# A change to a kernel

A Trainium2 kernel in raw Bass. Each change is traced through the code before it is run; then its result is given, and at the end why.

## The inputs

From the reference program:

~~~python
D_MODEL = 1024
BATCH = 1
SEQ = 128
DEPTH = 2
DEC_BATCH = 1
DEC_SEQ = 256
PAST_LEN = 128
GRID_W = 64
RW_HEADS = 4
RW_N = 64
RW_W = RW_HEADS * RW_N
RW_LORA_W = 64
RW_LORA_A = 64
RW_LORA_G = 128
RW_DIR = RW_LORA_W + RW_LORA_A + RW_LORA_G
RW_IN = 3 * RW_W + 2 * RW_DIR
RW_GN_EPS = 64e-5
GLA_HEADS = 4
GLA_DK = 32
GLA_DV = 64
GLA_QK = GLA_HEADS * GLA_DK
GLA_W = GLA_HEADS * GLA_DV
GLA_LORA = 16
GLA_DIR = GLA_LORA + GLA_W
GLA_IN = 2 * GLA_QK + GLA_W + 2 * GLA_DIR
GLA_TAU = 16.0
GLA_CHUNK = 64
DIFF_HEADS = 4
DIFF_D = 64
DIFF_W = DIFF_HEADS * 2 * DIFF_D
DIFF_IN = 3 * DIFF_W
Q_BLOCK = 128
ROPE_BASE = 10000.0
MIX_W = RW_W + GLA_W + DIFF_W
IN_W = RW_IN + GLA_IN + DIFF_IN
D_FF = 2816
N_MOD = 9
LN_EPS = 1e-5
NORM_EPS = 1e-6
ALPHA = (2 * DEPTH) ** 0.25
BETA = (8 * DEPTH) ** -0.25
F32 = jnp.float32
kernel_name = 'hybrid_rwkv7_gla_diffattn_dit_step'
~~~

The reference program's inputs, by name, type and shape:

~~~text
x_prompt: float32 [1, 128, 1024]
x_sample: float32 [1, 256, 1024]
state_rwkv: float32 [1, 2, 2, 4, 64, 64]
state_gla: float32 [1, 2, 2, 4, 32, 64]
cache_diff_k: float32 [1, 2, 128, 4, 128]
cache_diff_v: float32 [1, 2, 128, 4, 128]
c: float32 [1, 1024]
c_ctx: float32 [1024]
w_ada: float32 [2, 1024, 9216]
b_ada: float32 [2, 9216]
ln_g: float32 [2, 3, 1024]
ln_b: float32 [2, 3, 1024]
ffn_w_gate: float32 [2, 2, 1024, 2816]
ffn_w_up: float32 [2, 2, 1024, 2816]
ffn_w_down: float32 [2, 2, 2816, 1024]
w_in: float32 [2, 1024, 3872]
w_out: float32 [2, 1024, 1024]
rw_mu: float32 [2, 2, 1280]
rw_k_k: float32 [2, 256]
rw_k_a: float32 [2, 256]
rw_w0: float32 [2, 2, 256]
rw_w_up: float32 [2, 2, 64, 256]
rw_a0: float32 [2, 2, 256]
rw_a_up: float32 [2, 2, 64, 256]
rw_g_up: float32 [2, 2, 128, 256]
rw_r_k: float32 [2, 2, 4, 64]
rw_gn_g: float32 [2, 2, 256]
rw_gn_b: float32 [2, 2, 256]
gla_a_up: float32 [2, 2, 16, 128]
gla_a_b: float32 [2, 2, 128]
gla_gn_g: float32 [2, 64]
diff_lam: float32 [2, 4, 64]
diff_gn_g: float32 [2, 128]
~~~

## The kernel

This version passes the check below. Parts that the changes do not touch are left out, as marked.

~~~python
import math
from contextlib import ExitStack
import numpy as np
import concourse.bass as bass
from concourse import mybir
F32 = mybir.dt.float32
I32 = mybir.dt.int32
FR = mybir.dt.float32r
ALU = mybir.AluOpType
ACT = mybir.ActivationFunctionType
AX = mybir.AxisListType.X
P = 128
# ... lines 13 to 47 left out
CHW = 2048
RING = 6
N_ADA = 12
# ... lines 51 to 62 left out
N_CHUNKS = N_ADA + 2 * N_FFN + N_FEAT + N_TOKM + N_OUT
ADA_SLOTS = 2
HALVES = 2 * N_ADA
EARLY_HALVES = 4
def project_stream():
# ... lines 68 to 73 left out
    for c in range(N_TOKM):
        out.append(("tokm", c))
        if q < N_ADA:
# ... lines 77 to 168 left out
        self.eng, self.sem, self.n = eng, sem, 0
# ... lines 170 to 179 left out
        self.row, self.rounded_row, self.at, self.top = row, rounded_row, 0, 0
# ... lines 181 to 188 left out
def trunk_kernel(nc, x_in, c_in, consts, weights, w_ad, par_in, ln_in, row_in, bgate_in, rw_state_in, gla_state_in,
                 kc_in, vc_in, first_ada, ada_in, b_first, y_out, rw_out, gla_out, k_out, v_out, dumps=None):
    with ExitStack() as ctx:
# ... lines 192 to 194 left out
        def sem(name, lasting=False):
            s = ctx.enter_context(nc.semaphore(name))
            if not lasting:
                every.append(s)
            return s
# ... lines 200 to 248 left out
        put.at = h_mark
# ... lines 250 to 254 left out
        ada_ring = put(ADA_SLOTS * CHW).rearrange("p (s n) -> p s n", s=ADA_SLOTS)
        mod_row = put(3 * DM)
        cache_mark = put.at
        put.at = h_mark
        res_tmp = put(GROUPS * DM).rearrange("p (g n) -> p g n", g=GROUPS)
        put.at = ffn_mark
# ... lines 261 to 274 left out
        put.at = att_mark
# ... lines 276 to 280 left out
        put.at = cache_mark
        kc = put(HEADS * PAST).rearrange("p (h t) -> p h t", h=HEADS)
        vc = put(DIFF_W)
        put.at = diff_mark
# ... lines 285 to 290 left out
        put.at = diff_mark
# ... lines 292 to 303 left out
        put.at = 0
# ... lines 305 to 307 left out
        put.at = mixer_mark
# ... lines 309 to 321 left out
        put.at = 0
# ... lines 323 to 327 left out
        put.at = unit_mark
        m4 = put(3 * heads_all).rearrange("p (q g d h n) -> p q g d h n", q=3, g=GROUPS, d=2, h=HEADS)
        rsb = by_head()
        put.at = unit_mark
# ... lines 332 to 335 left out
        put.at = 0
        xz = put(2 * heads_all).rearrange("p (s g d h n) -> p s g d h n", s=2, g=GROUPS, d=2, h=HEADS)
        assert put.at <= ffn_mark
        put.at = 0
        mt = put(heads_all).rearrange("p (g c d i n) -> p g c d i n", g=GROUPS, c=2, d=2, i=2)
        kr_tok = by_head()
        put.at = ffn_mark + 2 * WPAD
        am = by_head()
        off = by_head()
        assert put.at <= ffn_mark + 10 * WPAD
        put.at = ffn_mark + 2 * WPAD
        be_tok = by_head()
        kh_tok = by_head()
        put.at = kr_mark
        qt = put(heads_all).rearrange("p (g c d i n) -> p g c d i n", g=GROUPS, c=2, d=2, i=2)
        assert put.at <= kr_mark + 4 * WPAD
        put.at = be_mark
        nu = by_head()
        nw = by_head()
        assert put.at <= unit_mark
        put.at = unit_mark + 3 * heads_all
        zz = put(heads_all).rearrange("p (g c d i n) -> p g c d i n", g=GROUPS, c=2, d=2, i=2)
        spare = lnrow[:, :, :].rearrange("p s n -> p (s n)")
        wsb = spare[:, 0:heads_all].rearrange("p (g n) -> p g n", g=GROUPS)
        state_in = spare[:, 0:2 * 4 * P].rearrange("p (d n m) -> p d n m", d=2, n=4)
        state_sum = spare[:, 1024:1024 + 4 * P].rearrange("p (s d m) -> p s d m", s=2, d=2)
        put.at = kr_mark
        mixT_lo = put.rounded(KT * TOK).rearrange("p (k t) -> p k t", k=KT)
        assert put.at <= be_mark
        put.at = be_mark
        out_w_hi.append(put.rounded(UNIT))
        ggate = put(1536).rearrange("p (d g n) -> p d g n", d=2, g=GROUPS)
        assert put.at <= unit_mark
        put.at = 0
        mixT = put(KT * TOK).rearrange("p (k t) -> p k t", k=KT)
        mixT_hi = put.rounded(KT * TOK).rearrange("p (k t) -> p k t", k=KT)
        assert put.at <= ffn_mark + 10 * WPAD
        proj_w_hi = lnrow_r[:, :, :]
        neg_lam = small[:, 0:1]
        lam4 = small[:, 1:5]
        c0 = small[:, 8:18]
        ka1 = small[:, 18:20]
        att_max = small[:, 20:24].rearrange("p (b c) -> p b c", b=2)
        att_r = small[:, 24:28].rearrange("p (b c) -> p b c", b=2)
        att_sum = small[:, 28:52].rearrange("p (u c) -> p u c", c=2)
        diff_ss = small[:, 52:64]
        gla_ss = small[:, 64:88]
        gn_mean = small[:, 88:112]
        gn_var = small[:, 112:136]
        bonus = small[:, 136:160]
        first_bias = small[:, 160:176]
        ln_mv = small[:, 177:183].rearrange("p (g n) -> p g n", g=GROUPS)
        ln_r = small[:, 183:192].rearrange("p (g n) -> p g n", g=GROUPS)
        diff_gn = lnrow[:, 1, 0:P]
        eps_col = small[:, 176:177]
        arrived = [sem(f"arrived{s}") for s in range(RING)]
        used = sem("used")
        x_loaded = sem("x_loaded", True)
        y_stored = sem("y_stored", True)
        c_loaded = sem("c_loaded", True)
        silu_ready = sem("silu_ready", True)
        first_bias_loaded = sem("first_bias_loaded", True)
        par_loaded = sem("par_loaded", True)
        lnrow_loaded = sem("lnrow_loaded", True)
        gate_bias_loaded = sem("gate_bias_loaded", True)
        rows_clear = sem("rows_clear")
        meeting = sem("meeting")
        mods_done = sem("mods_done")
        cond_sum = sem("cond_sum")
# ... lines 405 to 411 stand in the diff
        gate_wide = sem("gate_wide")
        gate_ready = sem("gate_ready")
        acc_done = sem("acc_done")
        acc_read = sem("acc_read")
        stats_ready = sem("stats_ready")
        std_ready = sem("std_ready")
        rstd_ready = sem("rstd_ready")
        normed = sem("normed")
        scaled = sem("scaled")
        x_ready = sem("x_ready")
        x_last_ready = sem("x_last_ready")
        turned = sem("turned")
        turn_even = sem("turn_even")
        turn_odd = sem("turn_odd")
        h_rounded = sem("h_rounded")
        h_ready = sem("h_ready")
        w_rounded = sem("w_rounded")
        w_ready = sem("w_ready")
        act_rounded = sem("act_rounded")
        act_split = sem("act_split")
        mix_rounded = sem("mix_rounded")
        mix_split = sem("mix_split")
        tokm_half = sem("tokm_half")
        out_mm = sem("out_mm")
        gate_mm = sem("gate_mm")
        up_mm = sem("up_mm")
        silu_done = sem("silu_done")
        act_ready = sem("act_ready")
        c0_ready = sem("c0_ready")
        feat_mm = sem("feat_mm")
        feat_out = sem("feat_out")
        tokm_mm = sem("tokm_mm")
        tokm_out = sem("tokm_out")
        stored = sem("stored")
        rope_mm = sem("rope_mm")
        rope_done = sem("rope_done")
        scores_mm = sem("scores_mm")
        max_ready = sem("max_ready")
        exp_done = sem("exp_done")
        weights_ready = sem("weights_ready")
        weights_turned = sem("weights_turned")
        weightsT_ready = sem("weightsT_ready")
        att_mm = sem("att_mm")
        att_out = sem("att_out")
        att_var = sem("att_var")
        att_std = sem("att_std")
        lam_dots = sem("lam_dots")
        lam_exp = sem("lam_exp")
        gla_log_mm = sem("gla_log_mm")
        gla_cleared = sem("gla_cleared")
        gla_log_read = sem("gla_log_read")
        gla_log_abs = sem("gla_log_abs")
        gla_b_ready = sem("gla_b_ready")
        gla_dist = sem("gla_dist")
        gla_exp = sem("gla_exp")
        gla_scaled = sem("gla_scaled")
        gla_att_mm = sem("gla_att_mm")
        gla_att_read = sem("gla_att_read")
        gla_last = sem("gla_last")
        gla_last_exp = sem("gla_last_exp")
        gla_keys = sem("gla_keys")
        gla_keys_mm = sem("gla_keys_mm")
        gla_keysT = sem("gla_keysT")
        gla_out_mm = sem("gla_out_mm")
        gla_out_read = sem("gla_out_read")
        gla_state_mm = sem("gla_state_mm")
# ... lines 478 to 579 left out
        def row_base(j):
            return (0, HALVES, HALVES + 8)[j]
        def products_base(j):
            return (0, HALVES, HALVES + N_ADA)[j]
# ... lines 584 to 600 left out
        def modulation_rows(pe):
# ... lines 602 to 605 left out
            for i in range(16):
                if i % 4 == 0:
                    pe.wait_ge(mod_row_ready, i // 4 + 1)
# ... lines 609 to 614 left out
        def modulation_copies(sc):
            for b in range(4):
                sc.wait_ge(mod_row_mm, b + 1)
                sc.activation(mod_row[:, b * 512:b * 512 + 512], ps[b][:, :], ACT.Copy).then_inc(mod_row_ready, 1)
# ... lines 619 to 631 left out
        def clear(sems):
            for q in sems:
                nc.gpsimd.sem_clear(q)
            nc.all_engine_barrier()
        with nc.Block() as block:
            @block.sync
            def _(sp):
                for n in range(N_ADA):
                    if n >= RING:
                        sp.wait_ge(used, n - RING + 1)
                    sp.dma_start(ring[:, n % RING, :], first_ada[n]).then_inc(arrived[n % RING], 16)
            @block.tensor
            def _(pe):
                pe.wait_ge(silu_ready, 1)
                modulation_rows(pe)
                gate_rows(pe)
            @block.scalar
            def _(sc):
                sc.wait_ge(rows_clear, 1)
                sc.dma_start(silu_c[:, 0:16].rearrange("p (k c) -> p k c", k=KT), c_in).then_inc(c_loaded, 16)
                sc.wait_ge(c_loaded, 16)
                sc.activation(silu_c[:, 0:16], silu_c[:, 0:16], ACT.Silu).then_inc(silu_ready, 1)
                sc.dma_start(const[:, :], consts).then_inc(x_loaded, 16)
                sc.dma_start(x[:, :, :], x_in).then_inc(x_loaded, 16)
                modulation_copies(sc)
            @block.vector
            def _(ve):
                ve.memset(eps_col[:, :], LN_EPS)
                ve.wait_ge(first_bias_loaded, 16)
                modulation_sums(ve, 1, ps[6][:, 0:32], first_bias)
                gate_sums(ve)
            @block.gpsimd
            def _(po):
                po.memset(silu_c[:, :], 0.0).then_inc(rows_clear, 1)
                po.memset(gate_row[:, :], 0.0).then_inc(rows_clear, 1)
                po.wait_ge(rows_clear, 2)
                po.dma_start(gate_row[0:2, :], bgate_in[0, :, 0, :]).then_inc(gate_bias_loaded, 16)
                po.dma_start(first_bias, b_first).then_inc(first_bias_loaded, 16)
        clear([*arrived, used, mod_row_mm, mod_row_ready, mods_done, cond_sum, cond_ready, gate_row_ready, rows_clear])
        def layer(l, last):
            with nc.Block() as block:
                @block.sync
                def _(sp):
                    chunks = N_CHUNKS
                    rounds = chunks // RING
                    def load(n, slot):
                        sp.dma_start(ring[:, slot, :], weights[l, n]).then_inc(arrived[slot], 16)
                    for s in range(RING):
                        load(s, s)
                    with sp.Fori(1, rounds) as r:
                        for s in range(RING):
                            sp.wait_ge(used, r * RING + (s - RING + 1))
                            load(r * RING + s, s)
                    for n in range(rounds * RING, chunks):
                        sp.wait_ge(used, n - RING + 1)
                        load(n, n % RING)
                    if last:
                        for g in range(GROUPS):
                            if g < 2:
                                sp.wait_ge(x_ready, 2 * (NMIX - 1) + g + 1)
                            else:
                                sp.wait_ge(x_last_ready, NMIX)
                            sp.dma_start(y_out[:, g, :], x[:, g, :]).then_inc(y_stored, 16)
                        sp.wait_ge(y_stored, 16 * GROUPS)
                @block.tensor
                def _(pe):
# ... lines 698 to 704 stand in the diff
                            mm = pe.matmul(bank[rows_at, lo:lo + P], silu_c[:, 2 * (k % 2):2 * (k % 2) + 32],
                                           w[:, k, P * (i % 2):P * (i % 2) + P], start=(k % 2 == 0), stop=(k % 2 == 1),
                                           skip_group_check=True)
                        mm.then_inc(mod_row_mm, 1)
                    def turn_row(part, to, i):
                        return pe.matmul(to[:, 2 * i:2 * i + 2], part, sel[:, :, 0], start=True, stop=True,
                                         skip_group_check=True)
                    def spread_gate(j):
                        if j > 0:
                            pe.wait_ge(gate_row_ready, j)
                        pe.wait_ge(turn_even, 4 * j + 4)
                        for c in range(2):
                            for n in range(2):
                                pe.matmul(ps[4 + 2 * c + n][:, :], sel[:, c, :], gate_row[:, n * 512:n * 512 + 512],
                                          start=True, stop=True).then_inc(gate_wide, 1)
                    def turn_x(j):
                        for k in range(KT):
                            bank = ps[7] if k % 2 == 0 else ps[1]
                            if k >= 2:
                                pe.wait_ge(turn_even if k % 2 == 0 else turn_odd, 4 * j + k // 2)
                            for g in range(GROUPS):
                                if k == 0 and j > 0:
                                    if g < 2:
                                        pe.wait_ge(x_ready, 2 * (j - 1) + g + 1)
                                    else:
                                        pe.wait_ge(x_last_ready, j)
                                mm = pe.transpose(bank[:, g * P:g * P + P], x[:, g, k * P:k * P + P], ident)
                            mm.then_inc(turned, 1)
                    def three(out, ws, hs, start, stop, first_inc=None):
                        (w_h, w_l), (h_h, h_l) = ws, hs
                        mm = pe.matmul(out, w_h, h_h, start=start, stop=False, skip_group_check=True)
                        if first_inc is not None:
                            mm.then_inc(first_inc, 1)
                        pe.matmul(out, w_h, h_l, start=False, stop=False, skip_group_check=True)
                        return pe.matmul(out, w_l, h_h, start=False, stop=stop, skip_group_check=True)
                    def feed_forward(j, rides):
                        name = f"ffn{j}"
                        i0, rows0 = FT * (j // 2), row_base(j)
                        def unit(u):
                            pe.wait_ge(w_ready, UNITS[name] + u + 1)
                            return w_hi[:, u % HI_FFN, :], low_unit(name, u), used if u % 2 == 0 and u > 0 else None
                        def widen(bank, u, done, fresh=False):
                            hi, lo, free = unit(u)
                            for k in range(KT):
                                if fresh:
                                    pe.wait_ge(h_ready, KT * j + k + 1)
                                c = slice(k * P, k * P + P)
                                mm = three(bank[:, 0:TOK], (hi[:, c], lo[:, c]), (h_hi[:, k, :], h_lo[:, k, :]), k == 0,
                                           k == KT - 1, free if k == 0 else None)
                            mm.then_inc(done, 1)
                        def tile_up(f):
                            u = 0 if f == 0 else 3 * f - 1
                            if i0 + f > 0:
                                pe.wait_ge(silu_done, i0 + f)
                            if rides and f >= 2:
                                pe.wait_ge(mod_row_ready, rows0 + f + EARLY_HALVES - 2)
                                half_row(j, f + EARLY_HALVES - 2, ps[0], TOK)
                            widen(ps[0], u, gate_mm, fresh=(f == 0))
                            if rides and f == 1:
                                for i in range(EARLY_HALVES):
                                    half_row(j, i, ps[2 + i // 2], P * (i % 2))
                            if i0 + f > 0:
                                pe.wait_ge(act_ready, i0 + f)
                            if rides and f >= 2:
                                if f == 2:
                                    for i in range(EARLY_HALVES):
# ... lines 771 to 777 left out
                        def tile_down(f):
# ... lines 779 to 781 left out
                            if rides and first:
                                pe.wait_ge(mod_row_ready, rows0 + EARLY_HALVES)
# ... lines 784 to 806 left out
                    def project():
                        def row_part(q):
# ... lines 809 to 813 left out
                            if q in (2, 3, 4, 5, 6, 7):
                                pe.wait_ge(mod_row_ready, rows0 + q - 1)
                            elif q == 8:
                                pe.wait_ge(mod_row_ready, rows0 + 7)
# ... lines 818 to 828 left out
                        def turn_part(q):
                            pe.wait_ge(mod_row_ready, rows0 + q + 1)
# ... lines 831 to 836 left out
                        rows0 = row_base(1)
# ... lines 838 to 1255 left out
                        pe.wait_ge(z_out, 6)
                        pe.wait_ge(inner_out, 3)
                        pe.wait_ge(state_ready, 10)
                        outer((7, 5), 1)
                        outer((4, 0), 2)
                    def rwkv_gates():
                        for d in range(2):
                            for g in range(GROUPS):
                                t = slice(pcol(g), pcol(g) + P)
                                pe.matmul(ps[1 + 3 * d + g][:, 0:256], psh[:, d, t], g_up[:, d, :], start=True,
                                          stop=True).then_inc(gates_mm, 1)
                    def mix_out():
                        def turn(n):
                            k = OUT_ORDER[n]
                            if n >= 2:
                                pe.wait_ge(mix_read, n - 1)
                            elif n == 1:
                                pe.wait_ge(gates_out, 1)
                            for g in range(GROUPS):
                                mm = pe.transpose(ps[n % 2][:, g * P:g * P + P], mixed[:, g, k * P:k * P + P], ident)
                            mm.then_inc(mix_turned, 1)
                        for n in range(6):
                            turn(n)
                        for n in range(KT):
                            k = OUT_ORDER[n]
                            if n == 5:
                                pe.wait_ge(heads_out, 1)
                                turn(6)
                                turn(7)
                            pe.wait_ge(w_ready, UNITS["out"] + n + 1)
                            pe.wait_ge(mix_split, n + 1)
                            hi, lo = out_w_hi[n % HI_OUT], low_unit("out", n)
                            for g in range(GROUPS):
                                t = slice(g * P, g * P + P)
                                for h in range(2):
                                    c = slice(h * 512, h * 512 + 512)
                                    mm = three(ps[2 + 2 * g + h][:, :], (mixT_hi[:, k, t], mixT_lo[:, k, t]),
                                               (hi[:, c], lo[:, c]), n == 0, n == KT - 1,
                                               used if n % 2 == 0 and n > 0 and g == 0 and h == 0 else None)
                            if n < KT - 1:
                                mm.then_inc(out_mm, 1)
                        mm.then_inc(acc_done, 1)
                        pe.drain().then_inc(used, 1)
                    meet = Meeting(pe)
                    turn_x(0)
                    feed_forward(0, True)
                    pe.wait_ge(par_loaded, 16 * LAYER_DMAS * l + 16 * LAYER_DMAS)
                    turn_x(1)
                    project()
                    meet()
                    attention()
                    meet()
                    gla()
                    rwkv()
                    meet()
                    rwkv_units()
                    meet()
                    rwkv_gates()
                    mix_out()
                    turn_x(2)
                    feed_forward(2, not last)
                @block.scalar
                def _(sc):
                    own = Line(sc, line_s)
                    def round_unit(stretch, u, place):
                        n = PLACE[stretch, u // 2]
# ... lines 1322 to 1330 stand in the diff
                                sc.wait_ge(gate_wide, 4 * j + 2 * c + n + 1)
                                sc.activation(gate[:, c, n * 512:n * 512 + 512], ps[4 + 2 * c + n][:, :], ACT.Copy,
                                              scale=1.0 if j == 1 else 0.5).then_inc(gate_ready, 1)
                    def turn_x(j):
                        full = mix_h_full if j == 1 else h_full
                        if j > 0:
                            sc.wait_ge(cond_ready, j)
                        if j == 2:
                            for u in range(2):
                                round_unit(f"ffn{j}", u, w_hi[:, u, :])
                        for k in range(1, KT, 2):
                            sc.wait_ge(turned, KT * j + k + 1)
                            sc.activation(full[:, k, 0:P], ps[1][:, 0:P], ACT.Identity, bias=cond[:, k, 0:1],
                                          scale=cond[:, 8 + k, 0:1])
                            sc.activation(full[:, k, P:TOK], ps[1][:, P:TOK], ACT.Identity, bias=cond[:, k, 1:2],
                                          scale=cond[:, 8 + k, 1:2]).then_inc(turn_odd, 1)
                        if j == 0:
                            for u in range(2):
                                round_unit(f"ffn{j}", u, w_hi[:, u, :])
                        for k in range(KT):
                            if k % 2 == 0:
                                sc.wait_ge(turn_even, 4 * j + k // 2 + 1)
                            else:
                                sc.wait_ge(turn_odd, 4 * j + k // 2 + 1)
                            sc.activation(h_hi[:, k, :], full[:, k, :], ACT.Copy).then_inc(h_rounded, 1)
                    def feed_forward(j, rides):
                        name = f"ffn{j}"
                        i0 = FT * (j // 2)
                        def silu(f):
                            sc.wait_ge(gate_mm, i0 + f + 1)
                            if i0 + f > 0:
                                sc.wait_ge(act_ready, i0 + f)
                            sc.activation(sgt[:, f % 2, :], ps[0][:, 0:TOK], ACT.Silu).then_inc(silu_done, 1)
# ... lines 1364 to 1374 stand in the diff
                        gates(j)
                        for f in range(1, FT):
                            silu(f)
                            if rides:
                                if f == 1:
                                    sc.wait_ge(mod_row_mm, products_base(j) + EARLY_HALVES)
                                    for i in range(EARLY_HALVES):
                                        keep_row(i, ps[2 + i // 2], P * (i % 2))
                                else:
                                    keep_row(f + EARLY_HALVES - 2, ps[0], TOK)
                            for u in range(3 * f + 2, 3 * f + (5 if f < FT - 1 else 3)):
                                round_unit(name, u, w_hi[:, u % HI_FFN, :])
                    def norm(j):
                        def root(g):
                            sc.wait_ge(stats_ready, GROUPS * j + g + 1)
                            sc.activation(ln_r[:, g, 0:1], ln_mv[:, g, 1:2], ACT.Sqrt,
                                          bias=eps_col[:, 0:1]).then_inc(std_ready, 1)
                        def normalise(g):
                            sc.wait_ge(rstd_ready, GROUPS * j + g + 1)
                            sc.activation(x[:, g, :], x[:, g, :], ACT.Identity, bias=ln_r[:, g, 2:3],
                                          scale=ln_r[:, g, 1:2]).then_inc(normed, 1)
                        root(0)
                        root(1)
                        normalise(0)
                        root(2)
                        normalise(1)
                        normalise(2)
                    def project():
                        def round_feat(f):
                            if f >= HI_PROJ:
                                sc.wait_ge(feat_mm, f - HI_PROJ + 2)
                            round_unit("feat", f, proj_w_hi[:, f % HI_PROJ, :])
                        def round_tokm(m):
                            if m < HI_PROJ:
                                sc.wait_ge(feat_mm, 2 * N_FEAT - HI_PROJ + m + 2)
                            else:
                                q, part, end = tokm_place(m - HI_PROJ)
                                if end:
                                    sc.wait_ge(tokm_mm, GROUPS * q + GROUPS)
                                else:
                                    sc.wait_ge(tokm_half, m - HI_PROJ - q + 1)
                            round_unit("tokm", m, proj_w_hi[:, m % HI_PROJ, :])
                        round_feat(0)
                        round_feat(1)
                        sc.wait_ge(feat_mm, 1)
                        sc.activation(adT[0:64, :], ps[0][0:64, 0:TOK], ACT.Copy).then_inc(feat_out, 1)
                        gates(1)
                        def keep_part(q):
                            sc.wait_ge(mod_row_mm, products_base(1) + q + 1)
                            if q >= 2:
                                sc.wait_ge(part_turned, q - 1)
                            sc.activation(mod_part[:, q % 2, :], ps[4 + 2 * (q % 2)][:, 0:256],
                                          ACT.Copy).then_inc(mod_row_ready, 1)
                        for i in range(2 * N_FEAT):
                            sc.wait_ge(feat_mm, i + 2)
                            if i + 2 < 2 * N_FEAT:
                                round_feat(i + 2)
                            else:
                                round_tokm(i + 2 - 2 * N_FEAT)
                            bank = ps[(i + 1) % 4]
                            if i < 10:
                                sc.activation(praw[:, i, 1:1 + P], bank[:, 0:P], ACT.Copy)
                                out = praw[:, i, pcol(1):pcol(1) + LAT]
                                src, scale = bank[:, P:TOK], 1.0
                            elif i < 12:
                                out, src, scale = (qg, bank[:, 0:TOK], GLA_DK ** -0.5) if i == 10 else (kg, bank[:, 0:TOK], 1.0)
# ... lines 1441 to 1652 left out
                def _(ve):
# ... lines 1654 to 1678 left out
                    def feed_forward(j, rides):
                        name = f"ffn{j}"
                        i0, rows0 = FT * (j // 2), row_base(j)
                        def product(f):
# ... lines 1683 to 1685 left out
                            if rides and f == 16:
# ... lines 1687 to 1700 left out
                        if rides:
                            ve.wait_ge(mod_row_ready, rows0 + HALVES)
# ... lines 1703 to 2077 left out
                        own.link(ve.tensor_reduce(gn_mean, y, AX, ALU.add))
                        own.link(ve.tensor_scalar(gn_mean, gn_mean, 1.0 / 64, None, ALU.mult))
                        own.link(ve.tensor_tensor(y, y, gn_mean.unsqueeze(2).to_broadcast(heads), ALU.subtract))
                        own.link(ve.tensor_tensor(t, y, y, ALU.mult))
                        own.link(ve.tensor_reduce(gn_var, t, AX, ALU.add))
                        ve.tensor_scalar(gn_var, gn_var, 1.0 / 64, RW_GN_EPS, ALU.mult, ALU.add).then_inc(rw_var, 1)
                        weight(0)
                        low(0)
                        low(1)
                        weight(1)
                        for n in range(2, 6):
                            low(n)
                        for d in range(2):
                            own.step(ve.tensor_tensor(
                                gtmp2[:, d, :, :].rearrange("p g (h n) -> p (g h) n", h=HEADS),
                                vt[:, :, :].rearrange("p g (h n) -> p (g h) n", h=HEADS),
                                bonus[:, 12 * d:12 * d + 12].unsqueeze(2).to_broadcast([P, 12, 64]), ALU.mult))
                        ve.wait_ge(rw_std, 1)
                        own.link(ve.reciprocal(gn_var, gn_var))
                        own.link(ve.tensor_tensor(y, y, gn_var.unsqueeze(2).to_broadcast(heads), ALU.mult))
                        weight(2)
                        for d in range(2):
                            wide = [P, GROUPS, 256]
                            gain = row("gn_g")[:, 256 * d:256 * d + 256].unsqueeze(1).to_broadcast(wide)
                            shift = row("gn_b")[:, 256 * d:256 * d + 256].unsqueeze(1).to_broadcast(wide)
                            own.link(ve.tensor_tensor(yall[:, d, :, :], yall[:, d, :, :], gain, ALU.mult))
                            own.link(ve.tensor_tensor(yall[:, d, :, :], yall[:, d, :, :], shift, ALU.add))
                        weight(3)
                        own.link(ve.tensor_tensor(yall[:, :, :, :], yall[:, :, :, :], gtmp2[:, :, :, :], ALU.add))
                        ve.wait_ge(gates_out, 1)
                        own.link(ve.tensor_tensor(yall[:, :, :, :], yall[:, :, :, :], ggate[:, :, :, :], ALU.mult))
                        weight(4)
                        ve.tensor_tensor(mixed[:, :, 0:256], yall[:, 0, :, :], yall[:, 1, :, :],
                                         ALU.add).then_inc(heads_out, 1)
                        weight(5)
                        for n in range(6, KT):
                            low(n)
                            weight(n)
                    meet = Meeting(ve)
                    turn_x(0)
                    ve.wait_ge(par_loaded, 16 * LAYER_DMAS * l + 16 * LAYER_DMAS)
                    feed_forward(0, True)
                    norm(0)
                    turn_x(1)
                    project()
                    meet()
                    attention()
                    meet()
                    gla()
                    rwkv()
                    meet()
                    rwkv_units()
                    meet()
                    mix_out()
                    norm(1)
                    turn_x(2)
                    feed_forward(2, not last)
                    norm(2)
                @block.gpsimd
                def _(po):
                    def norm(j):
                        for g in range(2):
                            po.wait_ge(scaled, GROUPS * j + g + 1)
                            po.tensor_tensor(x[:, g, :], x[:, g, :], lnrow[:, 1, :], ALU.add).then_inc(x_ready, 1)
                        if j == 1:
# ... lines 2143 to 2148 stand in the diff
                        po.wait_ge(rows_clear, j + 1)
                        bias = bgate_in[l, :, j + 1, :] if j < NMIX - 1 else bgate_in[l + 1, :, 0, :]
                        po.dma_start(gate_row[0:2, :], bias).then_inc(gate_bias_loaded, 16)
                    def rwkv():
                        po.memset(st[:, :, 0, :], 0.0)
                        for d in range(2):
                            po.wait_ge(rates_ready, d + 1)
                            po.wait_ge(kk_ready, 1)
                            po.tensor_tensor(be[:, d, :, WIN], sa[:, :, WIN], kk[:, :, WIN], ALU.mult).then_inc(rate_kk, 1)
                            po.wait_ge(keys_ready, d + 1)
                            if d == 1:
                                po.wait_ge(bonus_mm, 1)
                            po.tensor_tensor(rkd[:, :, WIN], psh[:, 2:4, WIN], kn[:, :, WIN], ALU.mult).then_inc(bonus_in, 1)
                    def rwkv_units():
                        wide = [P, 2, HEADS, CHUNK]
                        for v in range(1, RW_LEVELS):
                            for g in range(GROUPS):
                                if v == 1:
                                    po.wait_ge(xz_first, g + 1)
                                    for s in range(2):
                                        half = xz[:, s, g, :, :, :].rearrange("p d h n -> p (d h) n")
                                        po.tensor_tensor(half, half, ident64.unsqueeze(1).to_broadcast([P, 2 * HEADS, CHUNK]),
                                                         ALU.add).then_inc(xz_ready, 1)
                                else:
                                    po.wait_ge(lx_mm, GROUPS * (v - 2) + g + 1)
                                po.tensor_tensor(off[:, g, :, :, :], am[:, g, :, :, :],
                                                 rw_halves[:, :, v - 1, :].unsqueeze(2).to_broadcast(wide),
                                                 ALU.mult).then_inc(off_ready, 1)
                    po.dma_start(par[:, :], par_in[l]).then_inc(par_loaded, 16)
                    po.dma_start(wad[:, :, :], w_ad[l]).then_inc(par_loaded, 16)
                    po.dma_start(rows[:, :], row_in[l].partition_broadcast(P)).then_inc(par_loaded, 16)
                    po.dma_start(kc, kc_in[l]).then_inc(par_loaded, 16)
# ... lines 2181 to 2187 stand in the diff
                    meet()
                    po.memset(g_att[:, :, :, :], 0.0).then_inc(gla_cleared, 1)
                    po.dma_start(g_st[:, :, 1, :], gla_state_in[l]).then_inc(gla_loaded, 16)
                    po.wait_ge(gla_out_read, 2 * GROUPS)
                    po.dma_start(st[:, :, 1, :], rw_state_in[l]).then_inc(rw_loaded, 16)
                    rwkv()
                    meet()
                    rwkv_units()
                    meet()
# ... lines 2197 to 2203 stand in the diff
        with nc.Fori(0, DEPTH - 1) as l:
            layer(l, False)
        layer(DEPTH - 1, True)
def kernel(**inputs):
    import concourse.bacc as _bacc
    from concourse.bass_utils import run_bass_kernel_spmd as _run
    a = {k: np.asarray(v) for k, v in inputs.items()}
    L = DEPTH
    def cols(w):
        n = w.shape[2] // 256
        return w.reshape(L, KT, P, n, 256).transpose(0, 3, 2, 1, 4).reshape(L, n, P, CHW)
    def ffn(f):
        g, u = (a[w][:, f].reshape(L, KT, P, FT, P).transpose(0, 3, 2, 1, 4).reshape(L, FT, P, UNIT)
                for w in ("ffn_w_gate", "ffn_w_up"))
        d = a["ffn_w_down"][:, f].reshape(L, FT, P, UNIT)
        order = [g[:, 0], u[:, 0]]
        for t in range(1, FT):
            order += [g[:, t], u[:, t], d[:, t - 1]]
        order.append(d[:, FT - 1])
        return np.stack([np.concatenate(order[i:i + 2], 2) for i in range(0, FFN_UNITS, 2)], 1)
    def tiles_(w):
        n = w.shape[2] // 256
        return w.reshape(L, KT, P, n, 2, P).transpose(0, 3, 2, 4, 1, 5).reshape(L, n, P, CHW)
    def rows_(w):
        n = w.shape[1] // 256
        return w.reshape(L, n, 2, P, DM).transpose(0, 1, 3, 2, 4).reshape(L, n, P, CHW)
    ada = cols(a["w_ada"]).reshape(L, NMIX, N_ADA, P, CHW)
    w_in = a["w_in"]
    gl, df = RW_IN, RW_IN + GLA_IN
    feat = tiles_(np.concatenate([w_in[:, :, 0:RW_IN + 2 * GLA_QK], w_in[:, :, df:df + 2 * DIFF_W]], 2))
    g0 = gl + 2 * GLA_QK + GLA_W
    half = GLA_LORA + GLA_W
    wide = np.stack([w_in[:, :, df + 2 * DIFF_W:],
                     np.concatenate([w_in[:, :, g0 + GLA_LORA:g0 + half],
                                     w_in[:, :, g0 + half + GLA_LORA:g0 + 2 * half]], 2)], 1)
    wide = wide.reshape(L, 2, 2, KT // 2, P, 512).transpose(0, 1, 2, 4, 3, 5).reshape(L, 4, P, CHW)
    tokm = np.concatenate([wide, cols(w_in[:, :, gl + 2 * GLA_QK:g0])], 1)
    w_out = rows_(a["w_out"].reshape(L, KT, P, DM)[:, list(OUT_ORDER)].reshape(L, DM, DM))
    mixing = {"feat": feat, "tokm": tokm, "ada2": ada[:, 2]}
    mixing = np.stack([mixing[name][:, c] for name, c in STREAM], 1)
    weights = np.concatenate([ffn(0), mixing, w_out, ffn(1)], 1)
    rides = np.stack([ada[:, 1], np.roll(ada[:, 0], -1, axis=0)], 1)
    assert weights.shape[1] == N_CHUNKS
    weights = np.ascontiguousarray(weights)
    ad = np.zeros((L, DM, 64), np.float32)
    for d in range(2):
        ad[:, :, 32 * d:32 * d + GLA_LORA] = w_in[:, :, g0 + d * half:g0 + d * half + GLA_LORA]
    ad = ad.reshape(L, KT, P, 64).transpose(0, 2, 1, 3)
    par = np.zeros((L, P, N_PAR), np.float32)
    def tiles(v, n):
        return np.moveaxis(v.reshape(L, -1, P), 2, 1)
    up = par[:, :, PAR["rw_up"]].reshape(L, P, 2, 256)
    up[:, 0:64] = a["rw_w_up"].transpose(0, 2, 1, 3)
    up[:, 64:128] = a["rw_a_up"].transpose(0, 2, 1, 3)
    par[:, :, PAR["rw_up"]] = up.reshape(L, P, 512)
    par[:, :, PAR["g_up"]] = a["rw_g_up"].transpose(0, 2, 1, 3).reshape(L, P, 512)
    for d in range(2):
        par[:, 32 * d:32 * d + GLA_LORA, PAR["gla_up"]] = a["gla_a_up"][:, d]
    b_ada = a["b_ada"].reshape(L, NMIX, 3, DM)
    later = np.concatenate([b_ada[:, 1:, 0:2], np.roll(b_ada[:, 0:1, 0:2], -1, axis=0)], 1)
    par[:, :, PAR["b_mod"]] = tiles(later, 8)
    par[:, :, PAR["mu"]] = tiles(a["rw_mu"], 10)
    par[:, :, PAR["k_k"]] = tiles(a["rw_k_k"], 2)
    par[:, :, PAR["k_a"]] = tiles(a["rw_k_a"], 2)
    par[:, :, PAR["w0"]] = tiles(a["rw_w0"], 2)
    par[:, :, PAR["a0"]] = tiles(a["rw_a0"], 2)
# ... lines 2270 to 2291 left out
    ins = {"x_in": xx, "c_in": cc, "consts": shape_constants(), "weights": weights, "w_ad": ad, "par_in": par,
           "ln_in": ln, "row_in": row, "bgate_in": bg, "rw_state": rw0.reshape(L, P, 2, P),
           "gla_state": gl0.reshape(L, P, 2, 256), "kc_in": kc, "vc_in": vc,
           "first_ada": ada[0, 0], "ada_in": rides, "b_first": tiles(b_ada[:, 0, 0:2], 8)[0]}
# ... lines 2296 to 2312 left out
~~~

## The check

Each version is built for the chip and then run in the instruction-level simulator with its race detector on. The run must end, and the outputs must be finite and agree with the reference within bounds. A version can fail by a data race, a semaphore race, a deadlock, NaN or inf, wrong values, a read of memory that it has not written, or a refusal by the build. The simulator fills memory that was never written with NaN and refuses most reads of bytes that still belong to an earlier tile.

## Change 1, to the kernel above

~~~diff
--- before.py
+++ after.py
@@ -405,7 +405,7 @@
         cond_ready = sem("cond_ready")
         mod_row_mm = sem("mod_row_mm")
         mod_row_ready = sem("mod_row_ready")
-        ada_arrived = [sem(f"ada_arrived{s}") for s in range(ADA_SLOTS)]
+        ada_arrived = [sem(f"ada_arrived{s}", True) for s in range(ADA_SLOTS)]
         gate_part = sem("gate_part")
         part_turned = sem("part_turned")
         gate_row_ready = sem("gate_row_ready")
@@ -698,7 +698,7 @@
                     def half_row(j, i, bank, lo):
                         n = N_ADA * (j // 2) + i // 2
                         if i % 2 == 0:
-                            pe.wait_ge(ada_arrived[n % ADA_SLOTS], 16 * (n // ADA_SLOTS + 1))
+                            pe.wait_ge(ada_arrived[n % ADA_SLOTS], 16 * N_ADA * l + 16 * (n // ADA_SLOTS + 1))
                         w = ada_ring[:, n % ADA_SLOTS, :].rearrange("p (k n) -> p k n", k=KT)
                         for k in ROW_ORDER:
                             rows_at = slice(32 * (k // 2), 32 * (k // 2) + 32)
@@ -1322,9 +1322,6 @@
                         if u % 2 == 0:
                             sc.wait_ge(arrived[n % RING], 16 * (n // RING + 1))
                         sc.activation(place, unit_of(stretch, u), ACT.Copy).then_inc(w_rounded, 1)
-                    def load_rows(j, n):
-                        slot = n % ADA_SLOTS
-                        sc.dma_start(ada_ring[:, slot, :], ada_in[l, j // 2, n]).then_inc(ada_arrived[slot], 16)
                     def gates(j):
                         for c in range(2):
                             for n in range(2):
@@ -1364,11 +1361,6 @@
                         def keep_row(i, bank, lo):
                             sc.wait_ge(mod_row_mm, products_base(j) + i + 1)
                             sc.activation(mod_row[:, i * P:i * P + P], bank[:, lo:lo + P], ACT.Copy).then_inc(mod_row_ready, 1)
-                            if i % 2 == 1 and i // 2 + ADA_SLOTS < N_ADA:
-                                load_rows(j, i // 2 + ADA_SLOTS)
-                        if rides:
-                            for n in range(ADA_SLOTS):
-                                load_rows(j, n)
                         for u in range(2, 5):
                             round_unit(name, u, w_hi[:, u, :])
                         silu(0)
@@ -2143,6 +2135,14 @@
                             po.wait_ge(x_ready, 2 * (j + 1))
                             po.wait_ge(x_last_ready, j + 1)
                             po.dma_start(lnrow[:, :, :], ln_in[l, j + 1].partition_broadcast(P)).then_inc(lnrow_loaded, 16)
+                    def load_rows(j):
+                        for n in range(N_ADA):
+                            slot = n % ADA_SLOTS
+                            if n == ADA_SLOTS:
+                                next_gate(j)
+                            if n >= ADA_SLOTS:
+                                po.wait_ge(mod_row_ready, row_base(j) + 2 * (n - ADA_SLOTS) + 2)
+                            po.dma_start(ada_ring[:, slot, :], ada_in[l, j // 2, n]).then_inc(ada_arrived[slot], 16)
                     def next_gate(j):
                         po.wait_ge(gate_wide, 4 * j + 4)
                         po.memset(gate_row[:, :], 0.0).then_inc(rows_clear, 1)
@@ -2181,7 +2181,7 @@
                     po.dma_start(vc, vc_in[l]).then_inc(par_loaded, 16)
                     po.dma_start(lnrow[:, :, :], ln_in[l, 0].partition_broadcast(P)).then_inc(lnrow_loaded, 16)
                     meet = Meeting(po)
-                    next_gate(0)
+                    load_rows(0)
                     norm(0)
                     next_gate(1)
                     meet()
@@ -2197,7 +2197,7 @@
                     po.dma_start(lnrow[:, :, :], ln_in[l, 1].partition_broadcast(P)).then_inc(lnrow_loaded, 16)
                     norm(1)
                     if not last:
-                        next_gate(2)
+                        load_rows(2)
                     norm(2)
             if not last:
                 clear(every)
~~~

### Trace

1. The diff, hunk by hunk.
- Hunk 1: `ada_arrived[0..1]` become lasting, so they leave `every` and are not reset by `clear(every)`.
- Hunk 2: the PE wait in `half_row` gains `16 * N_ADA * l`.
- Hunks 3 and 4: ScalarE loses `load_rows`, the two first loads in `feed_forward`, and the refill inside `keep_row`.
- Hunk 5: GpSimd gains `load_rows(j)`. It issues 12 DMAs into `ada_ring[:, slot, :]`, calls `next_gate(j)` at n = 2, and waits on `mod_row_ready` for n >= 2.
- Hunks 6 and 7: `next_gate(0)` becomes `load_rows(0)` and `next_gate(2)` becomes `load_rows(2)`.

2. Counts on `ada_arrived`. Layer 0 rides at j = 0 and j = 2: 24 loads, 12 per slot, 192 per semaphore = `16 * N_ADA`.
- Layer 0, j = 0: n = 0 waits for slot 0 >= 16; n = 11 waits for slot 1 >= 96.
- Layer 0, j = 2: n = 12 + i // 2. n = 12 waits for slot 0 >= 112; n = 23 waits for slot 1 >= 192. N_ADA is even, so the slots match GpSimd's `n % 2`.
- Layer 1: 208 up to 288.
The base matches the carried count. `16 * LAYER_DMAS * l + ...` is already an expression of that form in a PE wait, so no new operand kind appears.

3. Refill of a slot, j = 0. Can load n overwrite chunk n - 2 while PE reads it? The wait is `mod_row_ready >= row_base(j) + 2 * (n - 2) + 2`. For n = 2 it is 2, which means `keep_row(0)` and `keep_row(1)` are complete. `keep_row(1)` waited for `mod_row_mm >= products_base + 2`, raised by the last matmul of half 1. The Trainium skill page "TensorE: Matmul & The Clock Gate" states that matmuls complete in program order, so chunk 0 is fully read. For n = 11 the wait is 20, after half 19, the end of chunk 9. For j = 2 the base is 24 + 8 = 32: 24 increments from ffn0 plus eight from `keep_part` (PE waits up to `rows0 + 8`, in `turn_part` at q = 7). So n = 2 waits for 34, two `keep_row` calls into ffn2. Only one DMA per slot is in flight, since each refill follows a PE wait on the previous full 16. The refills are ordered.

4. Deadlock on GpSimd, j = 0. The order is loads 0 and 1, `next_gate(0)` waiting for `gate_wide >= 4`, then loads 2 to 11, then `norm(0)`. ScalarE runs `gates(j)` before `silu(1)`, and `gates` waits for the same `gate_wide` values, so those increments cannot depend on a `keep_row`. The `spread_gate` call site is left out. Loads 0 and 1 serve the four early halves at f = 1. ScalarE then raises `mod_row_ready` to 4. Load 2 needs 2 and load 3 needs 4. At f = 2 PE waits for 4 and runs half 4 on chunk 2. Load 4 needs 6, reached after half 5 at f = 3, and PE first needs it at f = 6. No cycle forms. `norm(0)` follows the feed-forward anyway.

5. First loads of j = 0. They stand at the start of the layer, behind the previous barrier. `ada_ring` is put before `cache_mark`, so it does not overlap `kc` and `vc`. It does lie behind `h_mark`, where `put.at = h_mark` places `res_tmp`, which is 3 × 1024 floats. Lines 250 to 254, which give the offset of `ada_ring` from `h_mark`, are left out. The earlier layer ends in `clear(every)` with `all_engine_barrier`, so these two loads are ordered against prior use.

6. First loads of j = 2, which lost their waits. On ScalarE they were issued inside `feed_forward(2)`, after `turn_x(2)`. That function waits for `cond_ready >= 2`, `turned >= 16 + k + 1` and `turn_even`. PE's `turn_x(2)` waits for `x_ready >= 2 * 1 + g + 1` and `x_last_ready >= 2`. The old loads therefore followed `mix_out` and the compute of `norm(1)` on every engine.
The new loads follow GpSimd's `norm(1)`. It waits for `scaled >= 4` and `scaled >= 5`, and with `j == 1` it runs `po.wait_ge(x_ready, 2 * (j + 1))`, that is 4, and `po.wait_ge(x_last_ready, j + 1)`, that is 2. These are the same values PE's `turn_x(2)` waits for. So the mixer, `mix_out` and VectorE's `norm(1)`, with any use of `res_tmp` there, are complete before the loads issue. The body of VectorE's `norm` is left out. The signal `x_last_ready` marks its last group.

7. What remains unordered is `turn_x(2)` itself. Does it touch `ada_ring` bytes? Of the `put` buffers it writes `h_full`, `h_hi`, `h_lo` and `w_hi`; it also reads `cond` and `x`. If `h_full` aliased `ada_ring`, the early loads would race at j = 2, and also at j = 0, where they now run alongside `turn_x(0)`. The old first loads came behind ScalarE's reads of `h_full` for `h_hi` in program order only, and VectorE's low split was not waited for: ScalarE only increments `h_rounded`, and no wait on `h_ready` is printed for it. An alias with `h_full` would probably have raced with that split already. `h_hi`, `h_lo` and `w_hi` stay live during the rides, so they cannot overlap the ring. The lines that place `h_full` are left out, and no printed line shows an overlap.

8. `next_gate` position. At j = 0 it now follows two DMA issues, and at j = 2 likewise. Its waits (`gate_wide >= 12`, `rows_clear >= 3`) and counts are unchanged. `gate_wide >= 12` needs `spread_gate(2)`, which ScalarE's `gates(2)` also needs before any `keep_row`, so load 2 (34) is reachable. In the last layer `load_rows(2)` is skipped, matching `rides = not last`.

9. Semaphore ordering. `ada_arrived` is no longer cleared. Each increment of 16 is waited on exactly by PE before the next DMA on that slot issues. For load 12 the chain runs from PE's wait for 96 through the norms and the meetings. For the first load of layer 1 it runs through the barrier. GpSimd's waits on `mod_row_ready` are met only by ScalarE's in-order increments. In the last layer all 12 loads are awaited by PE. The DMA is a plain SWDGE copy into SBUF with the same source and destination, 128 partitions × 8 KiB, and legal from this queue.

10. Weighing. The counts match over both layers, refills are closed by the `mod_row_ready` wait, and no wait cycle forms. The riskiest new accesses are the two unguarded loads of `load_rows(2)` into a shared region. They are closed by `po.wait_ge(x_last_ready, j + 1)` and `po.wait_ge(x_ready, 2 * (j + 1))` in `norm(1)`. A residual data race with `h_full` during `turn_x` depends on unprinted layout lines. The forecast is a pass.

Verdict before the run: it passes the check (chance of passing: 66 in 100).

### Result

The version passed the check. It also gave the right result on a Trainium2 chip.

## Why change 1 passed

A near version failed with a semaphore race:

~~~text
SemaphoreRace: Pool (I-19588) drains, which waits for semaphore $122 ada_arrived0 to reach 288, the software DGE's count for the DMAs it queued on it, but the semaphore is at 96 after being decremented or cleared without a dma_reset: on hardware Pool is still waiting (dma_reset the semaphore before clearing it).
~~~

From that version to this one:

~~~diff
--- before.py
+++ after.py
@@ -406,5 +406,5 @@
         mod_row_mm = sem("mod_row_mm")
         mod_row_ready = sem("mod_row_ready")
-        ada_arrived = [sem(f"ada_arrived{s}") for s in range(ADA_SLOTS)]
+        ada_arrived = [sem(f"ada_arrived{s}", True) for s in range(ADA_SLOTS)]
         gate_part = sem("gate_part")
         part_turned = sem("part_turned")
@@ -699,5 +699,5 @@
                         n = N_ADA * (j // 2) + i // 2
                         if i % 2 == 0:
-                            pe.wait_ge(ada_arrived[n % ADA_SLOTS], 16 * (n // ADA_SLOTS + 1))
+                            pe.wait_ge(ada_arrived[n % ADA_SLOTS], 16 * N_ADA * l + 16 * (n // ADA_SLOTS + 1))
                         w = ada_ring[:, n % ADA_SLOTS, :].rearrange("p (k n) -> p k n", k=KT)
                         for k in ROW_ORDER:
~~~

The weak point was the reset of `ada_arrived` between layers. The loads into `ada_ring` moved from ScalarE to GpSimd, whose DMAs are SWDGE according to the Trainium skill page "DMA: Bandwidth & Descriptors". The deciding rule comes from the message: the software DGE keeps its own count for the DMAs it queued on a semaphore, a Pool drain waits for that count, and a clear without `dma_reset` leaves the semaphore below it.

Slot 0 takes 12 loads in layer 0 (192) and 6 in layer 1 (96), 288 in all. In the near version `clear(every)` zeroed the first 192, so the semaphore stood at 96 when I-19588, a Pool drain in the last layer, wanted 288. The original kernel cleared the same semaphores, but there ScalarE issued the loads through HWDGE, outside that count.

`sem(f"ada_arrived{s}", True)` keeps both semaphores out of `every`, as is done for `par_loaded` and `lnrow_loaded`. The term `16 * N_ADA * l` moves the waits of layer 1 to 208 through 288. Without it, the carried 192 would meet waits of 16 through 96 before any data landed (not run). The hang that the message predicts for the near version on the chip was not run.

The trace in hindsight. Steps 2 and 9 decided it: the counts 96, 112, 192, 208 and 288 hold, and `ada_arrived` is no longer cleared. Neither step said why the lasting flag is required, namely the software DGE's count, and step 10 ranked the first loads of `load_rows(2)` as the riskiest place instead.

Steps 4 to 7 rested on left-out lines: the `spread_gate` call site, the offset of `ada_ring` from `h_mark`, VectorE's `norm`, and the place of `h_full`. Step 7 closed on a guess. The run with the race detector reported no race with `h_full` or `res_tmp` and no wait cycle, which settles those doubts for the check.

To carry over. When a DMA moves from the ScalarE or sync queue to GpSimd, check whether its completion semaphore is in a list that `sem_clear` resets without `dma_reset`. If the semaphore is made lasting instead, recount every wait on it with the increments carried over from earlier layers.
